# A change to a kernel

A Trainium2 kernel in Tile for eight cores. Each change is traced through the code before it is run; then its result is given, and at the end why.

## The inputs

From the reference program:

~~~python
D_MODEL = 2048
BATCH = 1
SEQ = 256
DEPTH = 1
GRID_W = 64
CTX_LEN = 256
MLA_HEADS = 8
Q_LORA = 512
KV_LORA = 256
NOPE_DIM = 128
ROPE_DIM = 64
V_DIM = 128
QK_DIM = NOPE_DIM + ROPE_DIM
ROPE_THETA = 10000.0
Q_BLOCK = 128
CHUNK = 128
SGU_GROUPS = 8
SGU_WIDTH = 1024
SGU_GROUP_DIM = SGU_WIDTH // SGU_GROUPS
D_FF = ((8 * D_MODEL // 3 + 255) // 256) * 256
N_BRANCH = 2
N_MOD = 6
EPS = 1e-6
OFF_KVC = Q_LORA
OFF_U = OFF_KVC + KV_LORA + ROPE_DIM
OFF_V = OFF_U + SGU_WIDTH
OFF_GATE = OFF_V + SGU_WIDTH
IN_COLS = OFF_GATE + N_BRANCH * D_MODEL
kernel_name = "hybrid_mla_sgu_prefix_dit_block"
_first_inputs = setup_float32
_narrow_inputs = setup_float32
~~~

The reference program's inputs, by name, type and shape, before any split over the cores:

~~~text
x: bfloat16 [1, 256, 2048]
c: bfloat16 [1, 2048]
ctx: bfloat16 [1, 256, 2048]
c_ctx: bfloat16 [2048]
w_mod: bfloat16 [1, 2048, 12288]
b_mod: bfloat16 [1, 12288]
norm1_g: bfloat16 [1, 2048]
w_in: bfloat16 [1, 2048, 6976]
q_norm_g: bfloat16 [1, 512]
kv_norm_g: bfloat16 [1, 256]
w_uq: bfloat16 [1, 512, 1536]
w_ukv: bfloat16 [1, 256, 2048]
qk_norm_q: bfloat16 [1, 192]
qk_norm_k: bfloat16 [1, 192]
sgu_norm_g: bfloat16 [1, 1024]
sgu_norm_b: bfloat16 [1, 1024]
w_spatial: bfloat16 [1, 8, 128, 128]
b_spatial: bfloat16 [1, 8, 128]
w_br_attn: bfloat16 [1, 1024, 2048]
w_br_sgu: bfloat16 [1, 1024, 2048]
w_out: bfloat16 [1, 2048, 2048]
norm2_g: bfloat16 [1, 2048]
w_ffn_in: bfloat16 [1, 2048, 11264]
w_ffn_out: bfloat16 [1, 5632, 2048]
~~~

## The kernel

This version passes the check below. Parts that the changes do not touch are left out, as marked.

~~~python
import contextlib
import ml_dtypes
import numpy as np
from concourse import bass, mybir
F32 = mybir.dt.float32
BF = mybir.dt.bfloat16
ALU = mybir.AluOpType
AF = mybir.ActivationFunctionType
AX = mybir.AxisListType
G8 = [list(range(8))]
EPS = 1e-6
WINDOW = 1100 * 1024
ALL = ("core_a", "core_b", "hbm")
def input_shard_spec():
    return {
        "x": (None, None, ALL),
        "ctx": (None, None, ALL),
        "w_uq": (None, None, ALL),
        "w_ukv": (None, None, ALL),
        "w_spatial": (None, ALL, None, None),
        "b_spatial": (None, ALL, None),
        "sgu_norm_g": (None, ALL),
        "sgu_norm_b": (None, ALL),
        "w_br_attn": (None, None, ALL),
        "w_br_sgu": (None, None, ALL),
        "w_out": (None, None, ALL),
        "norm1_g": (None, ALL),
        "norm2_g": (None, ALL),
        "w_ffn_out": (None, None, ALL),
    }
def _tables():
    freqs = 10000.0 ** (-np.arange(16) / 16.0)
    tab = np.zeros((2, 2, 2, 16, 64))
    for part, pos in ((0, np.arange(4)), (1, np.arange(64))):
        ang = freqs[:, None] * pos[None, :]
        tab[0, part, :, :, :len(pos)] = np.cos(ang)
        tab[1, part, 0, :, :len(pos)] = -np.sin(ang)
        tab[1, part, 1, :, :len(pos)] = np.sin(ang)
    return tab.reshape(128, 64).astype(np.float32), np.eye(128).astype(ml_dtypes.bfloat16)
def kernel(tc, ins, outs):
    nc = tc.nc
    out = outs[0]
    V, S, P, PE = nc.vector, nc.scalar, nc.gpsimd, nc.tensor
    rope_np, const_np = _tables()
    rope_d = nc.inline_tensor(rope_np, name="rope_tab")
    const_d = nc.inline_tensor(const_np, name="const_tab")
    with contextlib.ExitStack() as es:
        es.enter_context(tc.manual_schedule())
        pool = es.enter_context(tc.sbuf_pool(name="sb", bufs=1))
        wp = es.enter_context(tc.sbuf_pool(name="wt", bufs=1))
        tp = es.enter_context(tc.sbuf_pool(name="tp", bufs=8))
        pm = es.enter_context(tc.psum_pool(name="pm", bufs=5))
        ps = es.enter_context(tc.psum_pool(name="ps", bufs=3))
        def sb(name, shape, dt=BF):
            return pool.tile(shape, dt, name=name)
        def wt(name, shape, offset):
            return wp.tile(shape, BF, name=name, offset=offset)
        cnt = [0]
        def tmp(shape, dt=BF):
            cnt[0] += 1
            return tp.tile(shape, dt, name=f"tmp{cnt[0]}", tag="tmp")
        def mmt(shape, dt=F32):
            cnt[0] += 1
            return pm.tile(shape, dt, name=f"mm{cnt[0]}", tag="mm")
        def smt(shape, dt=F32):
            cnt[0] += 1
            return ps.tile(shape, dt, name=f"sm{cnt[0]}", tag="sm")
        loads = []
        def load(dst, src, nbytes=131072, after=None):
            ins = nc.sync.dma_start(out=dst, in_=src)
            total = nbytes
            dep = mybir.DependencyInfo(mybir.DependencyClass.Sync, mybir.DependencyReason.DATA)
            for name, n in reversed(loads):
                total += n
                if total > WINDOW:
                    tc.add_manual_dep(ins.ins, name, dep, reason="load window")
                    break
            if after is not None:
                tc.add_manual_dep(ins.ins, after.ins.name, dep, reason="behind the exchange")
            loads.append((ins.ins.name, nbytes))
            return ins
        warm_in = sb("warm_in", [128, 512])
        V.memset(warm_in[:], 0.0)
        def warm(n):
            pw_ = smt([128, 512])
            for _ in range(n):
                PE.matmul(pw_[:], lhsT=warm_in[:, 0:128], rhs=warm_in[:], start=True, stop=True)
        RA, RB, RC, RD = 0, 16384, 45056, 67584
        ss_all = sb("ss_all", [128, 8, 4], F32)
        lrecv = [sb(f"lrecv{e}", [128, 8, n]) for e, n in enumerate((160, 128))]
        lat_all = [sb(f"lat_all{e}", [128, 8, n]) for e, n in enumerate((160, 128))]
        hx_all = sb("hx_all", [128, 8, 512])
        vs_all = sb("vs_all", [128, 8, 4], F32)
        os_all = sb("os_all", [128, 2, 8, 256])
        oT_all, sT_all = os_all[:, 0], os_all[:, 1]
        m_all = sb("m_all", [128, 2, 8, 256])
        y_all = sb("y_all", [128, 2, 8, 264])
        y2_all = sb("y2_all", [128, 8, 1], F32)
        f_c0 = hx_all
        f_c1, f_t = [], []
        for n0, buf in ((1024, os_all), (2048, m_all)):
            flat = buf[:].rearrange("p a r f -> p (a r f)")
            f_c1.append((flat[:, 0:n0].rearrange("p (r f) -> p r f", r=8),
                         flat[:, n0:3072].rearrange("p (r f) -> p r f", r=8)))
            f_t.append(flat[:, 3072:3584].rearrange("p (i f) -> p i f", i=4))
        fin = y_all[:, :, :, 0:256]
        vecs = sb("vecs", [25, 128])
        P.memset(vecs[:], 0.0)
# ... lines 109 to 120 left out
        pid = nc.sync.partition_id()
        S.dma_start(out=xs[:], in_=ins["x"][0].rearrange("(t p) f -> p t f", p=128))
        S.dma_start(out=cs[:], in_=ins["ctx"][0].rearrange("(t p) f -> p t f", p=128))
        S.dma_start(out=cT[:, 0, :], in_=ins["c"][0].rearrange("(p j) -> p j", p=128))
        S.dma_start(out=cT[:, 1, :], in_=ins["c_ctx"].rearrange("(p j) -> p j", p=128))
        gqn = sb("gqn", [128, 4])
        P.dma_start(out=const[:, 0:128], in_=const_d[:, :])
        for r0, n, w, src in (
            (0, 2, 128, ins["norm1_g"][0].rearrange("(r n) -> r n", n=128)),
            (2, 2, 128, ins["norm2_g"][0].rearrange("(r n) -> r n", n=128)),
            (8, 2, 128, ins["kv_norm_g"][0].rearrange("(r n) -> r n", n=128)),
            (10, 1, 128, ins["qk_norm_q"][0:1, 0:128]),
            (11, 1, 128, ins["qk_norm_k"][0:1, 0:128]),
            (12, 1, 64, ins["qk_norm_q"][0:1, 128:192]),
        ):
            P.dma_start(out=vecs[r0:r0 + n, 0:w], in_=src)
        P.dma_start(out=gqn[:], in_=ins["q_norm_g"][0].rearrange("(p j) -> p j", p=128))
        wm1 = wt("wm1", [128, 16, 2, 256], RA)
        j0 = 0
        for nj in (4, 4, 4, 4):
            for i in range(2):
                load(wm1[:, j0:j0 + nj, i, :], wm_v[:, j0:j0 + nj, i, bass.ds(pid * 256, 256)], 65536 * nj)
            j0 += nj
            if j0 == 8:
                load(vecs[13:25, :],
                     ins["b_mod"][0].rearrange("(i n) -> i n", i=6)[:, bass.ds(pid * 256, 256)]
                     .rearrange("i (b n) -> i b n", n=128), 6144)
        wl = wt("wl", [128, 2, 832], RB + 24576)
        for j in range(2):
            load(wl[:, j, :], ins["w_in"][0, bass.ds(pid * 256 + 128 * j, 128), 0:832], 212992)
        win = wt("win", [128, 16, 768], RB)
        win_v = ins["w_in"][0].rearrange("(j p) n -> p j n", p=128)
        def load_win(c0, n, base, step, jn, after=None, qs=(0, 1, 2, 3)):
            for q in qs:
                load(win[:, q * jn:(q + 1) * jn, c0:c0 + n],
                     win_v[:, q * jn:(q + 1) * jn, bass.ds(pid * step + base, n)], 262144, after)
        wuq = sb("wuq", [128, 4, 192])
        wukv = sb("wukv", [128, 2, 256])
        load(wuq[:], ins["w_uq"][0].rearrange("(p j) n -> p j n", p=128), 196608)
        load(wukv[:], ins["w_ukv"][0].rearrange("(j p) n -> p j n", p=128))
        load_win(128, 128, 1856, 128, 4, None, (0,))
        wsp = sb("wsp", [128, 128])
        bsp = sb("bsp", [1, 128])
        bsg = sb("bsg", [1, 128])
        ones = sb("ones", [128, 128])
        V.memset(ones[:], 1.0)
        ones32 = sb("ones32", [128, 128], F32)
        V.memset(ones32[:], 1.0)
        mhalf = sb("mhalf", [128, 4], F32)
        V.memset(mhalf[:], -0.5)
        def rsqrt_small(dst, src, n):
            P.tensor_tensor(dst, src, mhalf[:, 0:n], op=ALU.pow)
        with tc.collective(
            replica_groups=G8, sems=26,
            shared_outs=[t[:] for t in (ss_all, *lrecv, *lat_all, hx_all, vs_all, os_all, m_all, y_all, y2_all)],
        ) as cc:
            sems = list(cc.sems)
            mark = sb("mark", [1, 1], F32)
            def allgather(dst, src, pattern="R p f -> S p R f", marked=False):
                sem = sems.pop(0)
                inc = cc.remote_dma_broadcast_einops(dst, src, remote_sem=sem, repeat=pattern)
                cc.wait_inc(sem, inc, acquire=[dst])
                if marked:
                    return P.memset(mark[:], 0.0)
            def alltoall(dst, src, marked=False):
                sem = sems.pop(0)
                inc = cc.remote_dma_broadcast_einops(dst, src, remote_sem=sem, rearrange="R p S f -> S p R f")
                cc.wait_inc(sem, inc, acquire=[dst])
                if marked:
                    return P.memset(mark[:], 0.0)
            ss = sb("ss", [128, 4], F32)
            for t in range(2):
                S.activation(tmp([128, 256])[:], xs[:, t, :], AF.Square, accum_out=ss[:, t:t + 1])
                S.activation(tmp([128, 256])[:], cs[:, t, :], AF.Square, accum_out=ss[:, 2 + t:3 + t])
            allgather(ss_all[:], ss[:])
            th = sb("th", [128, 2, 16], F32)
            S.activation(th[:], cT[:], AF.Tanh, scale=0.5)
# ... lines 198 to 201 left out
            for g in range(4):
                p = slice(32 * g, 32 * g + 32)
                if g % 2 == 0:
                    src = rtab[p, 0:4].rearrange("p (a o) -> p a o", o=1)
                else:
                    src = rtab[p, :].rearrange("p (o n) -> p o n", o=1)
                S.copy(rope[p, :].rearrange("p (a n) -> p a n", a=4), src.broadcast_to([32, 4, 64]))
            for g in range(2):
                p = slice(64 * g, 64 * g + 64)
# ... lines 211 to 241 left out
            def mod_part1(js, blocks=(0, 1)):
                for j in js:
                    for i in blocks:
                        for b in range(2):
                            PE.matmul(pmod[:, 2 * i + b, :], lhsT=wm1[:, j, i, 128 * b:128 * b + 128], rhs=sc[:, j, :],
                                      start=(j == 0 and i == 0 and b == 0), stop=(j == 15), skip_group_check=True)
# ... lines 248 to 277 left out
            def latent(e, s0, k, c0, eng):
                pl = mmt([128, 2, 256])
                for s in range(2):
                    for j in range(2):
                        cols = slice(512 + 128 * s, 640 + 128 * s) if e == 0 else slice(c0 + s, 512, 4)
                        PE.matmul(pl[:, s, :], lhsT=wl[:, j, cols], rhs=h[:, k, j, :],
                                  start=(s == 0 and j == 0), stop=(j == 1), skip_group_check=True)
                eng(part[e][:, :, s0:s0 + 2, :].rearrange("p S s i -> p s S i"),
                    pl[:].rearrange("p s (S i) -> p s S i", i=32))
            latent(0, 0, 0, 0, V.tensor_copy)
            latent(0, 2, 1, 0, S.copy)
            pl = mmt([128, 256])
            for k in range(2):
                for j in range(2):
                    PE.matmul(pl[64 * k:64 * k + 64, :], lhsT=wl[:, j, 768:832], rhs=h[:, k, j, :],
                              start=(j == 0), stop=(j == 1), skip_group_check=True)
            V.tensor_copy(part[0][:, :, 4, :], pl[:].rearrange("p (S i) -> p S i", i=32))
            alltoall(lrecv[0][:], part[0][:].rearrange("p S s i -> p S (s i)"))
            latent(1, 0, 0, 0, S.copy)
            latent(1, 2, 0, 2, V.tensor_copy)
            trig = alltoall(lrecv[1][:], part[1][:].rearrange("p S s i -> p S (s i)"), marked=True)
            load_win(128, 128, 1856, 128, 4, trig, (1, 2))
            S.activation(tmp([128, 1], F32)[:], mhalf[:, 0:1], AF.Gelu)
            xT = sb("xT", [128, 2, 256])
            pt = smt([128, 2, 256], BF)
            for j in range(2):
                for t in range(2):
                    PE.transpose(pt[:, j, 128 * t:128 * t + 128], xs[:, t, 128 * j:128 * j + 128], ident)
            V.tensor_copy(xT[:], pt[:])
            ident32 = sb("ident32", [128, 128], F32)
            V.tensor_copy(ident32[:], ident)
            gqk = sb("gqk", [128, 1], F32)
            V.tensor_tensor(gqk[:], vec[:, 10:11], vec[:, 11:12], op=ALU.mult)
            tq = sb("tq", [128, 256], F32)
            V.tensor_scalar_mul(tq[:], rope[:, 0:256], gq2[:, 0:1])
            pv2 = smt([128, 2], BF)
            PE.transpose(pv2[:], vecs2[:], ident[0:2, 0:2])
            vec2 = sb("vec2", [128, 2])
# ... lines 316 to 332 left out
                    V.tensor_copy(wr_out[:, :, b, hh, :], wr_in[:, :, b, 1 - hh, :])
            for j in range(2):
                V.tensor_scalar_mul(wkv[:, j, :], wukv[:, j, :], vec[:, 8 + j:9 + j])
            warm(1)
            lat = [sb(f"lat{e}", [128, n]) for e, n in enumerate((160, 128))]
            pls = mmt([128, 288])
            pvv = mmt([128, 2, 128])
            vg = sb("vg", [128, 2, 128], F32)
            vst = sb("vst", [128, 4], F32)
            def hchunk(k):
                return hx_all[:, k // 2, 256 * (k % 2):256 * (k % 2) + 256]
            def v_part(q):
                for t in range(2):
                    for k in range(4 * q, 4 * q + 4):
                        PE.matmul(pvv[:, t, :], lhsT=hchunk(k)[:, 128 * t:128 * t + 128], rhs=win[:, k, 128:256],
                                  start=(t == 0 and k == 0), stop=(k == 15), skip_group_check=True)
            trigs = []
            for e, c in ((0, slice(0, 160)), (1, slice(160, 288))):
                for r in range(8):
                    PE.matmul(pls[:, c], lhsT=ident, rhs=lrecv[e][:, r, :], start=(e == 0 and r == 0), stop=(r == 7),
                              skip_group_check=True)
                S.copy(lat[e][:], pls[:, c])
                trigs.append(allgather(lat_all[e][:], lat[e][:], marked=True))
                if e == 0:
                    load_win(128, 128, 1856, 128, 4, trigs[0], (3,))
                    v_part(0)
            trig = trigs[1]
            load_win(0, 128, 832, 128, 4, trig)
            load(wsp[:], ins["w_spatial"][0, 0], 65536)
            load(bsp[:], ins["b_spatial"][0], 1024)
            load(bsg[:], ins["sgu_norm_b"][0:1, :], 256)
            load_win(256, 256, 2880, 256, 4)
            load_win(512, 256, 4928, 256, 4)
            def slot(s, n=1):
                buf, s = (lat_all[0], s - 4) if s >= 4 else (lat_all[1], s)
                return buf[:, :, 32 * s:32 * (s + n)].rearrange("p R (s i) -> p s R i", i=32)
            kf = sb("kf", [128, 3, 128], F32)
            V.tensor_scalar_mul(kf[:, 0:2, :], rope[:].rearrange("p (t n) -> p t n", t=2), gk2[:, 0:1])
            V.tensor_scalar_mul(kf[:, 2, :], ones32[:], gk2[:, 0:1])
            wba = wt("wba", [128, 8, 256], RC + 14336)
            wbs = wt("wbs", [128, 8, 256], RC + 18432)
            wo = wt("wo", [128, 16, 256], RD)
            wm20 = wt("wm20", [128, 16, 2, 256], RA)
            blocks = {2: wm20[:, :, 0, :], 4: wm20[:, :, 1, :], 3: wt("wm23", [128, 16, 256], RC)[:],
                      5: sb("wm25", [128, 16, 256])[:]}
            last_mod = []
            def load_mod(i, after=None, qs=range(4)):
                for q in qs:
                    last_mod.append(load(blocks[i][:, 4 * q:4 * q + 4, :], wm_v[:, 4 * q:4 * q + 4, i, bass.ds(pid * 256, 256)],
                                         262144, after))
            def load_rows(w, nm, nj, qs=None, after=None):
                for q in qs or range(nj // 4):
                    load(w[:, 4 * q:4 * q + 4, :],
                         ins[nm][0].rearrange("(j p) n -> p j n", p=128)[:, 4 * q:4 * q + 4, :], 262144, after)
            load_mod(2)
            load_mod(4)
            load_rows(wba, "w_br_attn", 8)
            load_rows(wbs, "w_br_sgu", 8)
            load_rows(wo, "w_out", 16, range(1))
            gt = sb("gt", [128, 4, 256])
            def gate(b):
                pg = mmt([128, 256])
                for k in range(16):
                    PE.matmul(pg[:], lhsT=win[:, k, 256 + 128 * b:384 + 128 * b], rhs=hchunk(k),
                              start=(k == 0), stop=(k == 15))
                return lambda: S.activation(gt[:, b, :], pg[:], AF.Tanh, scale=0.5)
            def u_part():
                pu = smt([128, 256])
                for k in range(16):
                    PE.matmul(pu[:], lhsT=win[:, k, 0:128], rhs=hchunk(k), start=(k == 0), stop=(k == 15))
                return pu
            m2 = sb("m2", [128, 8], F32)
            def mod2(i, j0=0, j1=16, pm2=None):
                pm2 = pm2 or smt([128, 2])
                for j in range(j0, j1):
                    for b in range(2):
                        PE.matmul(pm2[:, b:b + 1], lhsT=blocks[i][:, j, 128 * b:128 * b + 128],
                                  rhs=sc[:, j, 0:1], start=(j == 0 and b == 0), stop=(j == 15), skip_group_check=True)
                if j1 == 16:
                    V.tensor_tensor(m2[:, 2 * i - 4:2 * i - 2], pm2[:], vec[:, 13 + 2 * i:15 + 2 * i], op=ALU.add)
                return pm2
            kvl = sb("kvl", [128, 4, 256])
            krl = sb("krl", [128, 256])
            skv = tmp([128, 5, 256])
            sqc = tmp([128, 4, 256])
            V.tensor_copy(kvl[:].rearrange("p s (R i) -> p s R i", i=32), slot(4, 4))
            V.tensor_copy(krl[:].rearrange("p (R i) -> p R i", i=32), slot(8)[:, 0])
            V.tensor_tensor(skv[:, 4, :], krl[:], krl[:], op=ALU.mult)
            V.tensor_tensor(skv[:, 0:4, :], kvl[:], kvl[:], op=ALU.mult)
            pqnr = mmt([128, 2, 256])
            pqn, pqr = pqnr[:, 0, :], pqnr[:, 1, :]
            v_part(1)
            pkv = [mmt([128, 2, 256]) for _ in range(2)]
            for t in range(4):
                for j in range(2):
                    PE.matmul(pkv[t // 2][:, t % 2, :], lhsT=kvl[:, 2 * (t // 2) + j, 128 * (t % 2):128 * (t % 2) + 128],
                              rhs=wkv[:, j, :], start=(t % 2 == 0 and j == 0), stop=(j == 1), skip_group_check=True)
            pst = smt([128, 2, 4])
            for t in range(4):
                c = slice(128 * (t % 2), 128 * (t % 2) + 128)
                PE.matmul(pst[:, 1, t:t + 1], lhsT=skv[:, 4, c], rhs=const[:, 384 + t // 2:385 + t // 2],
                          start=(t == 0), stop=True, skip_group_check=True)
                for j in range(2):
                    PE.matmul(pst[:, 0, t:t + 1], lhsT=skv[:, 2 * (t // 2) + j, c], rhs=ones[:, 0:1],
                              start=False, stop=(j == 1), skip_group_check=True)
            pkf = smt([128, 3, 128])
            for t in range(3):
                PE.transpose(pkf[:, t, :], kf[:, t, :], ident32[:])
            pkr = mmt([128, 4, 128])
            for t in range(4):
                g = t // 2
                PE.matmul(pkr[:, t, :], lhsT=krl[:, 128 * (t % 2):128 * (t % 2) + 128],
                          rhs=const[:, 128 + 128 * g:256 + 128 * g], start=(t == 0), stop=True, skip_group_check=True)
            v_part(2)
            v_part(3)
            for j in range(4):
                PE.matmul(pqn, lhsT=wq[:, j, 0:128], rhs=slot(j)[:, 0], start=(j == 0), stop=(j == 3),
                          skip_group_check=True)
            for j in range(4):
                PE.matmul(pqr, lhsT=wq[:, j, 128:256], rhs=slot(j)[:, 0], start=False, stop=(j == 3),
                          skip_group_check=True)
            s1 = sb("s1", [128, 4], F32)
            for t in range(4):
                S.activation(tmp([128, 128])[:], pkv[t // 2][:, t % 2, 0:128], AF.Square, accum_out=s1[:, t:t + 1])
            S.activation(sqc[:].rearrange("p s (R i) -> p s R i", i=32), slot(0, 4), AF.Square)
            for t in range(2):
                S.activation(vg[:, t, :], pvv[:, t, :], AF.Gelu, accum_out=vst[:, t:t + 1])
            for t in range(2):
                S.activation(tmp([128, 128])[:], vg[:, t, :], AF.Square, accum_out=vst[:, 2 + t:3 + t])
            sqn = tmp([128, 256])
            sqr = tmp([64, 256])
            S.activation(sqn[:], pqn, AF.Square)
            S.activation(sqr[:], pqnr[0:64, 1, :], AF.Square)
            tk = sb("tk", [128, 3, 2, 64], F32)
            V.tensor_copy(tk[:].rearrange("p t a d -> p t (a d)"), pkf[:])
            gkr = tk[:, 2, 0, :]
            d0 = sb("d0", [128, 4], F32)
            V.tensor_scalar(d0[:], pst[:, 0, :], 1.0 / 256, EPS, op0=ALU.mult, op1=ALU.add)
            rkv = sb("rkv", [128, 4], F32)
            rsqrt_small(rkv[:], d0[:], 4)
            i0 = sb("i0", [128, 4], F32)
            V.reciprocal(i0[:], d0[:])
            qn = sb("qn", [128, 256])
            qr = sb("qr", [128, 256])
            V.tensor_tensor(i0[:], i0[:], s1[:], op=ALU.mult)
            d1 = sb("d1", [128, 4], F32)
            V.tensor_tensor(d1[:], i0[:], pst[:, 1, :], op=ALU.add)
            V.tensor_scalar(d1[:], d1[:], 1.0 / 192, EPS, op0=ALU.mult, op1=ALU.add)
            rk = sb("rk", [128, 4], F32)
            rsqrt_small(rk[:], d1[:], 4)
            kr0 = tmp([128, 4, 64], F32)
            kr1 = tmp([128, 2, 64], F32)
            V.tensor_tensor(kr0[:, 0:2, :], pkr[:, 0:2, 0:64], tk[:, 0:2, 0, :], op=ALU.mult)
            V.tensor_tensor(kr1[:], pkr[:, 0:2, 64:128], tk[:, 0:2, 1, :], op=ALU.mult)
            for t in range(2):
                V.tensor_tensor(kr0[:, 2 + t, :], pkr[:, 2 + t, 0:64], gkr, op=ALU.mult)
            V.tensor_tensor(kr0[:, 0:2, :], kr0[:, 0:2, :], kr1[:], op=ALU.add)
            V.tensor_scalar_mul(qn[:], pqn, gqk[:, 0:1])
            V.tensor_tensor(qr[:], pqr, tq[:], op=ALU.mult)
            rkn = sb("rkn", [128, 4], F32)
            V.tensor_tensor(rkn[:], rk[:], rkv[:], op=ALU.mult)
            allgather(vs_all[:], vst[:])
            pu = u_part()
            pq = smt([128, 4])
            for t in range(2):
                c = slice(128 * t, 128 * t + 128)
                PE.matmul(pq[:, t:t + 1], lhsT=sqn[:, c], rhs=ones[:, 0:1], start=(t == 0), stop=False,
                          skip_group_check=True)
                PE.matmul(pq[:, t:t + 1], lhsT=sqr[:, c], rhs=ones[0:64, 0:1], start=False, stop=True,
                          skip_group_check=True)
                for j in range(4):
                    PE.matmul(pq[:, 2 + t:3 + t], lhsT=sqc[:, j, c], rhs=ones[:, 0:1], start=False, stop=(j == 3),
                              skip_group_check=True)
            knt = tmp([128, 4, 128])
            krt = tmp([128, 4, 128])
            vv = sb("vv", [128, 4, 128])
            for t in range(4):
                if t % 2 == 0:
                    V.tensor_scalar_mul(knt[:, t, :], pkv[t // 2][:, t % 2, 0:128], rkn[:, t:t + 1])
# ... lines 512 to 514 left out
                kd = krt[:, t, :].rearrange("p (a d) -> p a d", a=2)
                ks = kr0[:, t:t + 1, :].broadcast_to([128, 2, 64])
                if t % 2 == 0:
                    V.tensor_scalar_mul(kd, ks, rk[:, t:t + 1])
                else:
                    S.activation(kd, ks, AF.Copy, scale=rk[:, t:t + 1])
            ug = sb("ug", [128, 256], F32)
            S.activation(ug[:], pu[:], AF.Gelu)
            rq = sb("rq", [128, 2], F32)
            e2 = sb("e2", [128, 2], F32)
            V.tensor_scalar(e2[:], pq[:, 2:4], EPS / 512, EPS * EPS, op0=ALU.mult, op1=ALU.add)
            V.scalar_tensor_tensor(rq[:], pq[:, 0:2], 1.0 / 192, e2[:], op0=ALU.mult, op1=ALU.add)
            rsqrt_small(rq[:], rq[:], 2)
            for t in range(4):
# ... lines 529 to 531 left out
            warm(3)
            ptr = [smt([128, 4, 128], BF) for _ in range(2)]
            for src, dst in ((knt, ptr[0]), (krt, ptr[1])):
                for t in range(4):
                    PE.transpose(dst[:, t, :], src[:, t, :], ident)
            S.copy(kn[:].rearrange("p (t c) -> p t c", t=4), ptr[0][:])
            V.tensor_copy(kr[:].rearrange("p (t c) -> p t c", t=4), ptr[1][:])
            S.activation(tmp([128, 1], F32)[:], mhalf[:, 0:1], AF.Exp)
            V.tensor_scalar_mul(rq[:], rq[:], 192.0 ** -0.5)
            pT = sb("pT", [128, 4, 256])
            psc = []
            for t in range(2):
                c = slice(128 * t, 128 * t + 128)
                sc_ = mmt([128, 512])
                PE.matmul(sc_[:], lhsT=qn[:, c], rhs=kn[:], start=True, stop=False)
                PE.matmul(sc_[:], lhsT=qr[:, c], rhs=kr[:], start=False, stop=True)
                psc.append(sc_)
            pw = smt([128, 128], BF)
            PE.transpose(pw[:], wsp[:], ident)
            gate_done = [gate(0), gate(1)]
            mx = [sb(f"mx{t}", [128, 1], F32) for t in range(2)]
# ... lines 553 to 555 left out
            dg = [sb(f"dg{t}", [128, 128]) for t in range(2)]
            pr = [tmp([128, 512]) for t in range(2)]
            for t in range(2):
                V.reduce_max(mx[t][:], psc[t][:], axis=AX.X)
# ... lines 560 to 587 left out
            for t in range(2):
                p_ = mmt([128, 4, 128])
                for kb in range(4):
                    PE.matmul(p_[:, kb, :], lhsT=pr[t][:, 128 * kb:128 * kb + 128], rhs=dg[t][:], start=(kb == 0),
                              stop=True, skip_group_check=True)
                ppt.append(p_)
            S.copy(pT[:, :, 0:128], ppt[0][:])
            V.tensor_copy(pT[:, :, 128:256], ppt[1][:])
            pbs = smt([128, 128])
            PE.matmul(pbs[:], lhsT=bs32[:, 0, :], rhs=bs32[:, 1, :], start=True, stop=False)
            PE.matmul(pbs[:], lhsT=ones[0:1, :], rhs=bsp[0:1, :], start=False, stop=True)
            mod2(2)
            po = mmt([128, 256])
            for t in range(2):
                c = slice(128 * t, 128 * t + 128)
                for kb in range(4):
                    PE.matmul(po[:, c], lhsT=vv[:, kb, :], rhs=pT[:, kb, c], start=(t == 0 and kb == 0), stop=(kb == 3),
                              skip_group_check=True)
            oT = sb("oT", [128, 256])
            V.tensor_copy(oT[:], po[:])
            allgather(oT_all, oT[:])
            ugg = sb("ugg", [128, 256], F32)
            ugb = sb("ugb", [128, 2, 128], F32)
            V.tensor_scalar_mul(ugg[:], ug[:], gk2[:, 1:2])
            V.tensor_tensor(ugb[:], ug[:].rearrange("p (t n) -> p t n", t=2),
                            pbs[:].rearrange("p (o n) -> p o n", o=1).broadcast_to([128, 2, 128]), op=ALU.mult)
            for g in gate_done:
                g()
            pmx = mmt([128, 256])
            for t in range(2):
                c = slice(128 * t, 128 * t + 128)
                PE.matmul(pmx[:, c], lhsT=vn[:, t, :], rhs=wsT[:], start=(t == 0), stop=True, skip_group_check=True)
            sT = sb("sT", [128, 256])
            st32 = tmp([128, 256], F32)
            V.tensor_tensor(st32[:], pmx[:], ugg[:], op=ALU.mult)
            V.tensor_tensor(sT[:], st32[:], ugb[:].rearrange("p t n -> p (t n)"), op=ALU.add)
            trig = allgather(sT_all, sT[:], marked=True)
            load_rows(wo, "w_out", 16, range(1, 4), trig)
            load_mod(3, None, range(1))
            gate(2)()
# ... lines 628 to 632 left out
            for th in range(2):
# ... lines 634 to 651 left out
                else:
# ... lines 653 to 655 left out
                    wfo = wt("wfo", [128, 44, 256], RC)
                    def load_ffn(q0, q1, after):
                        for c0, n, jn, qs in ((0, 256, 4, q0), (256, 448, 2, q1)):
                            for q in qs:
                                for hf in range(2):
                                    load(wfi[:, jn * q:jn * q + jn, 704 * hf + c0:704 * hf + c0 + n],
                                         wfi_v[:, jn * q:jn * q + jn, bass.ds(pid * 704 + 5632 * hf + c0, n)],
                                         256 * n * jn, after)
# ... lines 664 to 670 left out
            def sumsq(sq):
                p2 = smt([128, 1])
                for b in range(2):
                    PE.matmul(p2[:], lhsT=sq[:, b, :], rhs=ones[:, 0:1], start=(b == 0), stop=(b == 1))
                return p2
# ... lines 676 to 706 left out
            def transpose_xn(t):
                px = smt([128, 256])
                for b in range(2):
                    PE.transpose(px[:, 128 * b:128 * b + 128], xn[:, b, 128 * t:128 * t + 128], ident32[:])
                S.copy(xnt[:, t, :], px[:])
# ... lines 712 to 715 left out
            def act_dst(j, th):
                if j < 2:
                    return act_c0[:, j, 128 * th:128 * th + 128]
                return act_c1[th][:, j - 2, :] if j < 5 else act_t[th][:]
            drs = [sb(f"dr{th}", [128, 128], F32) for th in range(2)]
            def norm2_stats(th):
                r2c = sb(f"r2c{th}", [128, 1], F32)
                src = y_all[:, 1, :, 130:132] if th == 0 else y2_all[:]
                V.reduce_sum(r2c[:], src, axis=AX.XY)
                V.tensor_scalar(r2c[:], r2c[:], 1.0 / 2048, EPS, op0=ALU.mult, op1=ALU.add)
                rsqrt_small(r2c[:], r2c[:], 1)
                V.tensor_scalar_mul(drs[th][:], ident32[:], r2c[:, 0:1])
            def norm2(th):
                pr2 = smt([128, 128])
                PE.matmul(pr2[:], lhsT=ones32[:], rhs=drs[th][:], start=True, stop=True)
                S.copy(r2[:, th, :], pr2[:])
            def w_a(j, k):
                return wfi[:, k, 128 * j:128 * j + 128]
            def w_b(j, k):
                return wfi[:, k, 704 + 128 * j:832 + 128 * j]
            def w_t(j, k):
                return w5[:, k, :]
            class Block:
                def __init__(self, cols, th):
                    self.cols, self.th, self.N, self.per = cols, th, 128 + th, 4 - th
                    self.banks = []
                    for g in range(0, len(cols), self.per):
                        self.banks.append(mmt([128, min(self.per, len(cols) - g), self.N]))
                def view(self, e):
                    return self.banks[e // self.per][:, e % self.per, :]
                def run(self, k0, k1):
                    for k in range(k0, k1):
                        rhs = y_all[:, self.th, k // 2, 132 * (k % 2):132 * (k % 2) + self.N]
                        for e, (w, j) in enumerate(self.cols):
                            PE.matmul(self.view(e), lhsT=w(j, k), rhs=rhs, start=(k == 0 and e % self.per == 0),
                                      stop=(k == 15), skip_group_check=True)
                def evict(self, sh):
                    self.sh, self.out, th = sh, [], self.th
                    for g, bank in enumerate(self.banks):
                        n = bank.shape[1]
                        if th == 1:
                            V.tensor_copy(sh[:, self.per * g:self.per * g + n], bank[:, :, 128])
                        o = tmp([128, n, 128], F32)
                        V.tensor_tensor(o[:], bank[:, :, 0:128], r2[:, th:th + 1, :].broadcast_to([128, n, 128]),
                                        op=ALU.mult)
                        self.out.append(o)
# ... lines 762 to 786 left out
            def s2():
                p2 = sumsq(sq2)
                t_ = sb("s21", [128, 1], F32)
                V.tensor_copy(t_[:], p2[:])
                return t_[:]
# ... lines 792 to 821 left out
            wo_v = ins["w_ffn_out"][0].rearrange("(R x) n -> x R n", R=8)
            def load_wfo(js, after=None):
                for j in js:
                    for g in range(2):
                        load(wfo[:, 8 * j + 4 * g:8 * j + 4 * g + 4, :], wo_v[128 * j:128 * j + 128, 4 * g:4 * g + 4, :],
                             262144, after)
# ... lines 828 to 848 left out
            tc.add_manual_dep(cc.last_trigger.ins, last_mod[-2].ins.name,
# ... lines 850 to 854 left out
            pf.update({(0, e): mmt([128, 128]) for e in range(2)})
            def ffn_out(t, tiles, rs_=None, es_=None):
                for j in tiles:
                    for r in rs_ or range(8 if j < 5 else 4):
# ... lines 859 to 888 left out
            def finish(t, c, acc, last):
                gg = tmp([128, 128], F32)
                V.tensor_tensor(gg[:], acc, g2r[:, c], op=ALU.mult)
                V.tensor_tensor(fo[:, t, c], gg[:], xnt[:, t, c], op=ALU.add)
                allgather(fin[:, t, :, c], fo[:, t, c])
                if last:
                    nc.sync.dma_start(out=out[0, 128 * t:128 * t + 128, :].rearrange("p (r f) -> p r f", r=8),
                                      in_=fin[:, t])
# ... lines 897 to 909 left out
~~~

## The check

Each version is built for the chip and then run in the instruction-level simulator with its race detector on. The run must end, and the outputs must be finite and agree with the reference within bounds. A version can fail by a data race, a semaphore race, a deadlock, NaN or inf, wrong values, a read of memory that it has not written, or a refusal by the build. The simulator fills memory that was never written with NaN and refuses most reads of bytes that still belong to an earlier tile. Tile gives a tile its slot at its first write; tiles of one tag take their slots in the order in which the code first writes them, while other ready work may be reordered; a deadlock over slots is found when the kernel is built.

## Change 1, to the kernel above

~~~diff
--- before.py
+++ after.py
@@ -2,6 +2,7 @@
 import ml_dtypes
 import numpy as np
 from concourse import bass, mybir
+from concourse.libnrt import ArmIdentity, PhysicalAddress, get_dma_mask_from_physical
 F32 = mybir.dt.float32
 BF = mybir.dt.bfloat16
 ALU = mybir.AluOpType
@@ -37,6 +38,8 @@
         tab[1, part, 0, :, :len(pos)] = -np.sin(ang)
         tab[1, part, 1, :, :len(pos)] = np.sin(ang)
     return tab.reshape(128, 64).astype(np.float32), np.eye(128).astype(ml_dtypes.bfloat16)
+def _core_of_rank():
+    return {ArmIdentity(k, n=128).logical: k for k in range(128)}
 def kernel(tc, ins, outs):
     nc = tc.nc
     out = outs[0]
@@ -53,8 +56,8 @@
         ps = es.enter_context(tc.psum_pool(name="ps", bufs=3))
         def sb(name, shape, dt=BF):
             return pool.tile(shape, dt, name=name)
-        def wt(name, shape, offset):
-            return wp.tile(shape, BF, name=name, offset=offset)
+        def wt(name, shape, offset, dt=BF):
+            return wp.tile(shape, dt, name=name, offset=offset)
         cnt = [0]
         def tmp(shape, dt=BF):
             cnt[0] += 1
@@ -90,6 +93,7 @@
         lrecv = [sb(f"lrecv{e}", [128, 8, n]) for e, n in enumerate((160, 128))]
         lat_all = [sb(f"lat_all{e}", [128, 8, n]) for e, n in enumerate((160, 128))]
         hx_all = sb("hx_all", [128, 8, 512])
+        uv_in = sb("uv_in", [128, 4, 128])
         vs_all = sb("vs_all", [128, 8, 4], F32)
         os_all = sb("os_all", [128, 2, 8, 256])
         oT_all, sT_all = os_all[:, 0], os_all[:, 1]
@@ -148,8 +152,14 @@
         wl = wt("wl", [128, 2, 832], RB + 24576)
         for j in range(2):
             load(wl[:, j, :], ins["w_in"][0, bass.ds(pid * 256 + 128 * j, 128), 0:832], 212992)
-        win = wt("win", [128, 16, 768], RB)
+        win = wt("win", [128, 16, 512], RB)
+        wuv = wt("wuv", [128, 2, 8, 256], RB + 16384)
         win_v = ins["w_in"][0].rearrange("(j p) n -> p j n", p=128)
+        odd = pid % 2
+        pair = pid - odd
+        def load_uv(e, q, after=None):
+            load(wuv[:, e, 4 * q:4 * q + 4, :],
+                 win_v[:, bass.ds(odd * 8 + 4 * q, 4), bass.ds(pair * 128 + (1856, 832)[e], 256)], 262144, after)
         def load_win(c0, n, base, step, jn, after=None, qs=(0, 1, 2, 3)):
             for q in qs:
                 load(win[:, q * jn:(q + 1) * jn, c0:c0 + n],
@@ -158,7 +168,7 @@
         wukv = sb("wukv", [128, 2, 256])
         load(wuq[:], ins["w_uq"][0].rearrange("(p j) n -> p j n", p=128), 196608)
         load(wukv[:], ins["w_ukv"][0].rearrange("(j p) n -> p j n", p=128))
-        load_win(128, 128, 1856, 128, 4, None, (0,))
+        load_uv(0, 0)
         wsp = sb("wsp", [128, 128])
         bsp = sb("bsp", [1, 128])
         bsg = sb("bsg", [1, 128])
@@ -171,8 +181,8 @@
         def rsqrt_small(dst, src, n):
             P.tensor_tensor(dst, src, mhalf[:, 0:n], op=ALU.pow)
         with tc.collective(
-            replica_groups=G8, sems=26,
-            shared_outs=[t[:] for t in (ss_all, *lrecv, *lat_all, hx_all, vs_all, os_all, m_all, y_all, y2_all)],
+            replica_groups=G8, sems=27,
+            shared_outs=[t[:] for t in (ss_all, *lrecv, *lat_all, hx_all, uv_in, vs_all, os_all, m_all, y_all, y2_all)],
         ) as cc:
             sems = list(cc.sems)
             mark = sb("mark", [1, 1], F32)
@@ -188,6 +198,17 @@
                 cc.wait_inc(sem, inc, acquire=[dst])
                 if marked:
                     return P.memset(mark[:], 0.0)
+            phys_of = _core_of_rank()
+            def swap_in_pair(dst, src):
+                sem = sems.pop(0)
+                for arm in tc.SwitchCoreId([mybir.EngineType.Pool], n=128):
+                    rank = arm.logical % 8
+                    other = phys_of[arm.logical - rank + (rank ^ 1)]
+                    mask = get_dma_mask_from_physical(int(arm), other)
+                    pa = PhysicalAddress.from_phys(other, node_id=arm.node_id_4)
+                    assert pa.rid == arm.pa.rid
+                    cc.remote_dma(dst, src(rank % 2), remote_sem=sem, pid=pa.pnc, routing_id=pa.rid, dma_engine_mask=mask)
+                    cc.wait_inc(sem, get_dma_mask_from_physical(other, int(arm)).bit_count(), acquire=[dst])
             ss = sb("ss", [128, 4], F32)
             for t in range(2):
                 S.activation(tmp([128, 256])[:], xs[:, t, :], AF.Square, accum_out=ss[:, t:t + 1])
@@ -296,7 +317,8 @@
             latent(1, 0, 0, 0, S.copy)
             latent(1, 2, 0, 2, V.tensor_copy)
             trig = alltoall(lrecv[1][:], part[1][:].rearrange("p S s i -> p S (s i)"), marked=True)
-            load_win(128, 128, 1856, 128, 4, trig, (1, 2))
+            load_uv(0, 1, trig)
+            load_uv(1, 0, trig)
             S.activation(tmp([128, 1], F32)[:], mhalf[:, 0:1], AF.Gelu)
             xT = sb("xT", [128, 2, 256])
             pt = smt([128, 2, 256], BF)
@@ -336,16 +358,21 @@
             warm(1)
             lat = [sb(f"lat{e}", [128, n]) for e, n in enumerate((160, 128))]
             pls = mmt([128, 288])
-            pvv = mmt([128, 2, 128])
-            vg = sb("vg", [128, 2, 128], F32)
+            pvv = mmt([128, 2, 256])
+            vg = wt("vg", [128, 2, 128], RD + 6144, F32)
+            uv_out = wt("uv_out", [128, 2, 512], RD)
+            uv_own = wt("uv_own", [128, 512], RD + 2048, F32)
+            uv = wt("uv", [128, 512], RD + 4096, F32)
             vst = sb("vst", [128, 4], F32)
             def hchunk(k):
                 return hx_all[:, k // 2, 256 * (k % 2):256 * (k % 2) + 256]
+            odd_pe, odd_v = PE.partition_id() % 2, V.partition_id() % 2
+            hx_half = hx_all[:].rearrange("p r f -> p (r f)")
             def v_part(q):
-                for t in range(2):
-                    for k in range(4 * q, 4 * q + 4):
-                        PE.matmul(pvv[:, t, :], lhsT=hchunk(k)[:, 128 * t:128 * t + 128], rhs=win[:, k, 128:256],
-                                  start=(t == 0 and k == 0), stop=(k == 15), skip_group_check=True)
+                for k in range(4 * q, 4 * q + 4):
+                    for t in range(2):
+                        PE.matmul(pvv[:, t, :], lhsT=hx_half[:, bass.ds(odd_pe * 2048 + (256 * k + 128 * t), 128)],
+                                  rhs=wuv[:, 0, k, :], start=(t == 0 and k == 0), stop=(k == 7), skip_group_check=True)
             trigs = []
             for e, c in ((0, slice(0, 160)), (1, slice(160, 288))):
                 for r in range(8):
@@ -354,15 +381,14 @@
                 S.copy(lat[e][:], pls[:, c])
                 trigs.append(allgather(lat_all[e][:], lat[e][:], marked=True))
                 if e == 0:
-                    load_win(128, 128, 1856, 128, 4, trigs[0], (3,))
+                    load_uv(1, 1, trigs[0])
                     v_part(0)
             trig = trigs[1]
-            load_win(0, 128, 832, 128, 4, trig)
-            load(wsp[:], ins["w_spatial"][0, 0], 65536)
+            load(wsp[:], ins["w_spatial"][0, 0], 65536, trig)
             load(bsp[:], ins["b_spatial"][0], 1024)
             load(bsg[:], ins["sgu_norm_b"][0:1, :], 256)
-            load_win(256, 256, 2880, 256, 4)
-            load_win(512, 256, 4928, 256, 4)
+            load_win(0, 256, 2880, 256, 4)
+            load_win(256, 256, 4928, 256, 4)
             def slot(s, n=1):
                 buf, s = (lat_all[0], s - 4) if s >= 4 else (lat_all[1], s)
                 return buf[:, :, 32 * s:32 * (s + n)].rearrange("p R (s i) -> p s R i", i=32)
@@ -371,7 +397,6 @@
             V.tensor_scalar_mul(kf[:, 2, :], ones32[:], gk2[:, 0:1])
             wba = wt("wba", [128, 8, 256], RC + 14336)
             wbs = wt("wbs", [128, 8, 256], RC + 18432)
-            wo = wt("wo", [128, 16, 256], RD)
             wm20 = wt("wm20", [128, 16, 2, 256], RA)
             blocks = {2: wm20[:, :, 0, :], 4: wm20[:, :, 1, :], 3: wt("wm23", [128, 16, 256], RC)[:],
                       5: sb("wm25", [128, 16, 256])[:]}
@@ -388,18 +413,20 @@
             load_mod(4)
             load_rows(wba, "w_br_attn", 8)
             load_rows(wbs, "w_br_sgu", 8)
-            load_rows(wo, "w_out", 16, range(1))
             gt = sb("gt", [128, 4, 256])
             def gate(b):
                 pg = mmt([128, 256])
                 for k in range(16):
-                    PE.matmul(pg[:], lhsT=win[:, k, 256 + 128 * b:384 + 128 * b], rhs=hchunk(k),
+                    PE.matmul(pg[:], lhsT=win[:, k, 128 * b:128 * b + 128], rhs=hchunk(k),
                               start=(k == 0), stop=(k == 15))
                 return lambda: S.activation(gt[:, b, :], pg[:], AF.Tanh, scale=0.5)
             def u_part():
-                pu = smt([128, 256])
-                for k in range(16):
-                    PE.matmul(pu[:], lhsT=win[:, k, 0:128], rhs=hchunk(k), start=(k == 0), stop=(k == 15))
+                pu = smt([128, 2, 256])
+                for k in range(8):
+                    for g in range(2):
+                        PE.matmul(pu[:, g, :], lhsT=wuv[:, 1, k, 128 * g:128 * g + 128],
+                                  rhs=hx_half[:, bass.ds(odd_pe * 2048 + 256 * k, 256)],
+                                  start=(g == 0 and k == 0), stop=(k == 7), skip_group_check=True)
                 return pu
             m2 = sb("m2", [128, 8], F32)
             def mod2(i, j0=0, j1=16, pm2=None):
@@ -422,6 +449,9 @@
             pqnr = mmt([128, 2, 256])
             pqn, pqr = pqnr[:, 0, :], pqnr[:, 1, :]
             v_part(1)
+            pkf = smt([128, 3, 128])
+            for t in range(3):
+                PE.transpose(pkf[:, t, :], kf[:, t, :], ident32[:])
             pkv = [mmt([128, 2, 256]) for _ in range(2)]
             for t in range(4):
                 for j in range(2):
@@ -435,30 +465,26 @@
                 for j in range(2):
                     PE.matmul(pst[:, 0, t:t + 1], lhsT=skv[:, 2 * (t // 2) + j, c], rhs=ones[:, 0:1],
                               start=False, stop=(j == 1), skip_group_check=True)
-            pkf = smt([128, 3, 128])
-            for t in range(3):
-                PE.transpose(pkf[:, t, :], kf[:, t, :], ident32[:])
             pkr = mmt([128, 4, 128])
             for t in range(4):
                 g = t // 2
                 PE.matmul(pkr[:, t, :], lhsT=krl[:, 128 * (t % 2):128 * (t % 2) + 128],
                           rhs=const[:, 128 + 128 * g:256 + 128 * g], start=(t == 0), stop=True, skip_group_check=True)
-            v_part(2)
-            v_part(3)
+            pu = u_part()
             for j in range(4):
                 PE.matmul(pqn, lhsT=wq[:, j, 0:128], rhs=slot(j)[:, 0], start=(j == 0), stop=(j == 3),
                           skip_group_check=True)
             for j in range(4):
                 PE.matmul(pqr, lhsT=wq[:, j, 128:256], rhs=slot(j)[:, 0], start=False, stop=(j == 3),
                           skip_group_check=True)
+            S.copy(uv_out[:, :, 0:256].rearrange("p g (t n) -> p t g n", t=2),
+                   pvv[:].rearrange("p t (g n) -> p t g n", g=2))
+            V.tensor_copy(uv_own[:, 0:256].rearrange("p (t n) -> p t n", t=2), pvv[:, :, bass.ds(odd_v * 128, 128)])
             s1 = sb("s1", [128, 4], F32)
             for t in range(4):
                 S.activation(tmp([128, 128])[:], pkv[t // 2][:, t % 2, 0:128], AF.Square, accum_out=s1[:, t:t + 1])
             S.activation(sqc[:].rearrange("p s (R i) -> p s R i", i=32), slot(0, 4), AF.Square)
-            for t in range(2):
-                S.activation(vg[:, t, :], pvv[:, t, :], AF.Gelu, accum_out=vst[:, t:t + 1])
-            for t in range(2):
-                S.activation(tmp([128, 128])[:], vg[:, t, :], AF.Square, accum_out=vst[:, 2 + t:3 + t])
+            S.copy(uv_out[:, :, 256:512], pu[:])
             sqn = tmp([128, 256])
             sqr = tmp([64, 256])
             S.activation(sqn[:], pqn, AF.Square)
@@ -487,22 +513,10 @@
             for t in range(2):
                 V.tensor_tensor(kr0[:, 2 + t, :], pkr[:, 2 + t, 0:64], gkr, op=ALU.mult)
             V.tensor_tensor(kr0[:, 0:2, :], kr0[:, 0:2, :], kr1[:], op=ALU.add)
-            V.tensor_scalar_mul(qn[:], pqn, gqk[:, 0:1])
-            V.tensor_tensor(qr[:], pqr, tq[:], op=ALU.mult)
+            swap_in_pair(uv_in[:].rearrange("p a n -> p (a n)"), lambda b: uv_out[:, 1 - b, :])
+            V.tensor_copy(uv_own[:, 256:512], pu[:].rearrange("p g t -> p (g t)")[:, bass.ds(odd_v * 256, 256)])
             rkn = sb("rkn", [128, 4], F32)
             V.tensor_tensor(rkn[:], rk[:], rkv[:], op=ALU.mult)
-            allgather(vs_all[:], vst[:])
-            pu = u_part()
-            pq = smt([128, 4])
-            for t in range(2):
-                c = slice(128 * t, 128 * t + 128)
-                PE.matmul(pq[:, t:t + 1], lhsT=sqn[:, c], rhs=ones[:, 0:1], start=(t == 0), stop=False,
-                          skip_group_check=True)
-                PE.matmul(pq[:, t:t + 1], lhsT=sqr[:, c], rhs=ones[0:64, 0:1], start=False, stop=True,
-                          skip_group_check=True)
-                for j in range(4):
-                    PE.matmul(pq[:, 2 + t:3 + t], lhsT=sqc[:, j, c], rhs=ones[:, 0:1], start=False, stop=(j == 3),
-                              skip_group_check=True)
             knt = tmp([128, 4, 128])
             krt = tmp([128, 4, 128])
             vv = sb("vv", [128, 4, 128])
@@ -518,8 +532,18 @@
                     V.tensor_scalar_mul(kd, ks, rk[:, t:t + 1])
                 else:
                     S.activation(kd, ks, AF.Copy, scale=rk[:, t:t + 1])
-            ug = sb("ug", [128, 256], F32)
-            S.activation(ug[:], pu[:], AF.Gelu)
+            V.tensor_scalar_mul(qn[:], pqn, gqk[:, 0:1])
+            V.tensor_tensor(qr[:], pqr, tq[:], op=ALU.mult)
+            pq = smt([128, 4])
+            for t in range(2):
+                c = slice(128 * t, 128 * t + 128)
+                PE.matmul(pq[:, t:t + 1], lhsT=sqn[:, c], rhs=ones[:, 0:1], start=(t == 0), stop=False,
+                          skip_group_check=True)
+                PE.matmul(pq[:, t:t + 1], lhsT=sqr[:, c], rhs=ones[0:64, 0:1], start=False, stop=True,
+                          skip_group_check=True)
+                for j in range(4):
+                    PE.matmul(pq[:, 2 + t:3 + t], lhsT=sqc[:, j, c], rhs=ones[:, 0:1], start=False, stop=(j == 3),
+                              skip_group_check=True)
             rq = sb("rq", [128, 2], F32)
             e2 = sb("e2", [128, 2], F32)
             V.tensor_scalar(e2[:], pq[:, 2:4], EPS / 512, EPS * EPS, op0=ALU.mult, op1=ALU.add)
@@ -536,6 +560,14 @@
                     PE.transpose(dst[:, t, :], src[:, t, :], ident)
             S.copy(kn[:].rearrange("p (t c) -> p t c", t=4), ptr[0][:])
             V.tensor_copy(kr[:].rearrange("p (t c) -> p t c", t=4), ptr[1][:])
+            V.tensor_tensor(uv[:], uv_own[:], uv_in[:].rearrange("p a n -> p (a n)"), op=ALU.add)
+            for t in range(2):
+                S.activation(vg[:, t, :], uv[:, 128 * t:128 * t + 128], AF.Gelu, accum_out=vst[:, t:t + 1])
+            for t in range(2):
+                S.activation(tmp([128, 128])[:], vg[:, t, :], AF.Square, accum_out=vst[:, 2 + t:3 + t])
+            allgather(vs_all[:], vst[:])
+            ug = sb("ug", [128, 256], F32)
+            S.activation(ug[:], uv[:, 256:512], AF.Gelu)
             S.activation(tmp([128, 1], F32)[:], mhalf[:, 0:1], AF.Exp)
             V.tensor_scalar_mul(rq[:], rq[:], 192.0 ** -0.5)
             pT = sb("pT", [128, 4, 256])
@@ -605,6 +637,8 @@
                               skip_group_check=True)
             oT = sb("oT", [128, 256])
             V.tensor_copy(oT[:], po[:])
+            wo = wt("wo", [128, 16, 256], RD)
+            load_rows(wo, "w_out", 16, range(1))
             allgather(oT_all, oT[:])
             ugg = sb("ugg", [128, 256], F32)
             ugb = sb("ugb", [128, 2, 128], F32)
~~~

### Trace

1. The hunks, in order.
 - The libnrt import, `_core_of_rank`, and a dtype argument for `wt`.
 - `uv_in` [128,4,128] bf16 is added. `win` shrinks to [128,16,512], and `wuv` [128,2,8,256] sits at RB+16384.
 - `load_uv` uses `odd` and `pair`. It replaces the u and v column loads.
 - `sems=27`, with `uv_in` in `shared_outs`; `swap_in_pair` is new.
 - `pvv` grows to [128,2,256]. `vg`, `uv_out`, `uv_own` and `uv` go at RD.
 - `v_part` and `u_part` take half of the chunks for a pair's 256 columns. Gate columns shift down by 256.
 - `wo` moves behind `oT`, and `pkf` moves ahead of `pkv`.
 - `u_part` moves before `pqn`; copies into `uv_out` and `uv_own` are added.
 - `qn`, `qr` and `pq` move later. The Gelus, `vst` and its gather move behind the exchange.

2. Weight addresses, in bytes. `win` takes 16·512·2 = 16384, so RB to RB+16384. `wuv` takes 2·8·256·2 = 8192, ending at RB+24576, where `wl` begins. At RD: `uv_out` 0–2048, `uv_own` 2048–4096, `uv` 4096–6144, `vg` 6144–7168. `wo` takes 8192 from RD. `wbs` ends at RC+18432+4096 = RC+22528 = RD, so it does not touch them. In the ordinary pool `uv_in` adds 1024 and the old `vg` leaves 1024.

3. Does `wo` overwrite live data? Its first write is `load_rows(wo, "w_out", 16, range(1))`, written after `oT`. The printed readers of `uv` and `uv_own` come earlier. `vg` feeds `vn` in lines partly left out, and no printed line after `oT` reads `vg`. `uv_out` is read by the remote DMA, which also comes earlier in code. The slot is taken at the first write, after overlapping tiles are released, as `wm20` over `wm1` already needs. The remaining question is whether that release covers the DMA's reading; step 8 takes it up.

4. Index arithmetic. For rank 5, `odd`=1 and `pair`=4. `load_uv(0,0)` takes row chunks 8–11, columns 512+1856 = 2368 to 2624, which are the v columns of ranks 4 and 5. `load_uv(1,1)` takes chunks 12–15 from 512+832. PE reads `odd_pe * 2048 + (256 * k + 128 * t)`: k=0 gives chunk 8, k=3 chunk 11, k=7 with t=1 starts at 3968 and ends at 4096, the end of `hx_all`. Rank 4 covers chunks 0–7. Both halves together cover 16. Gate 0 reads columns 0–127 loaded from base 2880; gate 3 reads 384–511 from base 4928. These match the old columns.

5. Are the halves joined properly? Rank b sends `uv_out[:, 1 - b, :]`, the partner's group. It keeps `pvv[:, :, bass.ds(odd_v * 128, 128)]` and the 256 columns of `pu` at `odd_v * 256`, group b. In both buffers columns 0–255 are (t,n) and 256–511 are u over tokens. The add is own plus received, so each sum spans 16 chunks once. `uv` is then sliced in the same layout. One half goes through bf16, as the other activations do.

6. PSUM. `pvv` is 2·256·4 = 2048 bytes, one bank; `pu` likewise. Only `t == 0 and k == 0` (or g) starts. The Trainium skill, "PSUM — Partial Sum Buffer", says a first_mm clears the whole bank's bits and a later matmul overwrites where a bit is clear, so t=1 or g=1 begins cleanly. `v_part(0)` does k 0–3, `v_part(1)` k 4–7, and stop is at 7. ScalarE and VectorE both read `pvv` and `pu`; that same-bank pair of two engines is serialized by Tile's bank tracking.

7. Slots. In tag mm the first writes are pls, pvv, pkv0, pkv1, pkr, then pqnr, which needs pls back; the second `S.copy(lat[e]...)` frees it earlier. psc0 can take pvv, freed by the two copies; psc1 can take pkr, freed by the `kr0` and `kr1` products. In tag sm: pkf, pst, pu, pq (can take pkf, read by `tk`), warm (can take pst, read by `d0`, `d1`), ptr0 (can take pu, read by both copies), ptr1 (can take pq, read by `e2`, `rq`). No reader waits on its successor. In tag tmp: skv, four squares, sqc, sqn, sqr, kr0, kr1, knt, krt, two vg squares, the Exp dummy. The ninth can take skv, read at `pst`; the second vg square may need sqc, read at `pq`. `pq` does not depend on `vg`. No cycle forms.

8. The exchange. One semaphore is popped from 27, which is the earlier 26 plus one. Every arm names the same semaphore, but one arm runs per core. Can the count disagree? The sender's mask is `get_dma_mask_from_physical(int(arm), other)`; the receiver waits for the bit count of `get_dma_mask_from_physical(other, int(arm))`, the same ordered pair as the partner sends. Only the partner increments it. Does Pool block itself? The send depends on `uv_out` from ScalarE, fed by `pvv` and `pu`; none waits for the exchange. Pool's `rkv` and `rk` come before it, and `rq` after. Both partners send before waiting.
 As to `uv_out` being overwritten by `wo` before its DMA has been read: the DMA is a recorded reader of the tile. Also the partner sends its `vst` only after receiving this data, and `vs_all` presumably feeds `vn`, the reader that releases `vg`. The printed lines do not show `vn`, so this second chain is not complete on the page.

9. First reads. `uv_in` is acquired by the `wait_inc` in the arm and read by `V.tensor_tensor(uv[:], ...)`. `vst` gets all four columns before `allgather(vs_all[:], vst[:])`. `ug` is written before `ugg`. `qn` and `qr` are written before `psc`. `wuv` e=1 loads precede `u_part` on sync. `wo` rows 4–15 follow its declaration.

10. Operands. The offsets at registers lie on the free axis: PE within 4096, VectorE within 256 and 512 elements of fp32. The reads are element aligned, as the Trainium skill's "SBUF — State Buffer" page asks. `tensor_tensor` with fp32 and bf16 inputs, both in SBUF from partition 0, is legal. Pool touches no PSUM: its remote DMA source is `uv_out` in SBUF.

11. Weighing. Arithmetic, slots, semaphores and addresses agree. The riskiest access is the `wo` load over `uv_out`; the line that closes it is the DMA being a reader recorded before `load_rows(wo, "w_out", 16, range(1))`, with the release before the first write. Next is the build's handling of the 128-arm switch, whose routing assert the page cannot evaluate. The forecast is a pass, with residual risk in a race on that reuse or in a refusal.

Verdict before the run: it passes the check (chance of passing: 71 in 100).

### Result

The version passed the check.

## Why change 1 passed

A near version deadlocked:

~~~text
concourse.bass_interp.DeadlockException: Deadlock detected!
Tile uv_out_520 (needed by I-588, InstTensorCopy from kernel.py::481) is waiting for a slot of tag 'offset=67584 bytes=2048 bufs=1 align_bytes=32' of pool 'wt' (bufs=1); live tiles on the bytes of that tag's free slots: wo_493.
If tiles on the same bytes must be live at the same time, give one of them other bytes, for example with offset= or a larger ring window.
Core 0, ins I-589, InstTensorCopy from kernel.py::483 deadlocked waiting for instruction I-588, InstTensorCopy from kernel.py::481 to complete in instruction I-589
[cut]
~~~

From that version to this one:

~~~diff
--- before.py
+++ after.py
@@ -361,4 +361,7 @@
             pvv = mmt([128, 2, 256])
             vg = wt("vg", [128, 2, 128], RD + 6144, F32)
+            uv_out = wt("uv_out", [128, 2, 512], RD)
+            uv_own = wt("uv_own", [128, 512], RD + 2048, F32)
+            uv = wt("uv", [128, 512], RD + 4096, F32)
             vst = sb("vst", [128, 4], F32)
             def hchunk(k):
@@ -395,5 +398,4 @@
             wba = wt("wba", [128, 8, 256], RC + 14336)
             wbs = wt("wbs", [128, 8, 256], RC + 18432)
-            wo = wt("wo", [128, 16, 256], RD)
             wm20 = wt("wm20", [128, 16, 2, 256], RA)
             blocks = {2: wm20[:, :, 0, :], 4: wm20[:, :, 1, :], 3: wt("wm23", [128, 16, 256], RC)[:],
@@ -412,5 +414,4 @@
             load_rows(wba, "w_br_attn", 8)
             load_rows(wbs, "w_br_sgu", 8)
-            load_rows(wo, "w_out", 16, range(1))
             gt = sb("gt", [128, 4, 256])
             def gate(b):
@@ -446,6 +447,4 @@
             V.tensor_tensor(skv[:, 4, :], krl[:], krl[:], op=ALU.mult)
             V.tensor_tensor(skv[:, 0:4, :], kvl[:], kvl[:], op=ALU.mult)
-            uv_out = wt("uv_out", [128, 2, 512], RD)
-            uv_own = wt("uv_own", [128, 512], RD + 2048, F32)
             pqnr = mmt([128, 2, 256])
             pqn, pqr = pqnr[:, 0, :], pqnr[:, 1, :]
@@ -562,5 +561,4 @@
             S.copy(kn[:].rearrange("p (t c) -> p t c", t=4), ptr[0][:])
             V.tensor_copy(kr[:].rearrange("p (t c) -> p t c", t=4), ptr[1][:])
-            uv = wt("uv", [128, 512], RD + 4096, F32)
             V.tensor_tensor(uv[:], uv_own[:], uv_in[:].rearrange("p a n -> p (a n)"), op=ALU.add)
             for t in range(2):
@@ -640,4 +638,6 @@
             oT = sb("oT", [128, 256])
             V.tensor_copy(oT[:], po[:])
+            wo = wt("wo", [128, 16, 256], RD)
+            load_rows(wo, "w_out", 16, range(1))
             allgather(oT_all, oT[:])
             ugg = sb("ugg", [128, 256], F32)
~~~

The easiest place to break was the byte range at RD, shared by `wo` with `uv_out`, `uv_own`, `uv` and `vg`. `wo` takes 16·256·2 = 8192 bytes from 67584; the four others lie in its first 7168. By the task's rule a tile gets its slot at its first write, not at its `tile()` call.

In this version the first write of `wo`, `load_rows(wo, "w_out", 16, range(1))`, stands after `V.tensor_copy(oT[:], po[:])`, behind every printed use of those four tiles. So the uv tiles take the bytes first, and `wo` waits for releases that do not depend on `wo`.

The near version wrote that load earlier, after `load_rows(wbs, "w_br_sgu", 8)`. `wo` then held RD. It could not be released soon: its other rows are loaded by `load_rows(wo, "w_out", 16, range(1, 4), trig)`, behind the gather of `sT`, and `sT` needs `ugg`, so `ug`, so `uv` and `uv_own`, which lie on the bytes that `wo` held. The message fits: `uv_out_520`, needed by I-588, waits at offset 67584, 2048 bytes (2·512·2), and the live tile is `wo_493`. I-589 waits on I-588; likely the two copies of `pvv`, one bank read by ScalarE and VectorE. The moved `tile()` calls alone would not have cured it (not run).

The trace in hindsight. The forecast was right. Step 3 decided it: it places the first write of `wo` after the uses of the tiles under it. Step 11 names that same load as the riskiest access. Both treat the danger as a race on reuse; the near version shows the other face of it, a slot deadlock when `wo` is written first. Step 7 walked the mm, sm and tmp tags for cycles but not the `wt` bytes. Step 8's "Both partners send before waiting" is loose: `cc.wait_inc` in an arm only declares the count and holds no engine, and it is the later read of `uv_in` that waits, so Pool could not have blocked itself there. The result settles in the build the doubts over the 128-arm switch with its routing assert, and in the simulator those over reuse of `uv_out`; it settles neither as run on the chip. Steps 3 and 8 rest on left-out lines for the reader of `vg`, and step 8 on a guess that `vs_all` feeds `vn`.

To carry over. When a change puts short-lived tiles on the bytes of a long-lived weight tile, check that the weight's first load is written after the short-lived tiles' first writes, and that their last uses do not wait for it; the place of the `tile()` call does not decide it.
